# A change to a kernel

A Trainium2 kernel in Tile. Each change is traced through the code before it is run; then its result is given, and at the end why.

## The inputs

From the reference program:

~~~python
D_MODEL = 1024
BATCH = 1
SEQ = 512
DEPTH = 2
DEC_BATCH = 1
DEC_SEQ = 256
PAST_LEN = 128
ATT_HEADS = 4
ATT_QK_DIM = 64
ATT_V_DIM = 128
ATT_WIDTH = ATT_HEADS * ATT_V_DIM
LSTM_HEADS = 4
LSTM_QK_DIM = 64
LSTM_V_DIM = 128
LSTM_WIDTH = LSTM_HEADS * LSTM_V_DIM
MIX_WIDTH = ATT_WIDTH + LSTM_WIDTH
N_GATES = 4 * LSTM_HEADS
COL_WIDTHS = (ATT_HEADS * 2 * ATT_QK_DIM,
              ATT_HEADS * 2 * ATT_QK_DIM,
              ATT_WIDTH,
              LSTM_HEADS * LSTM_QK_DIM,
              LSTM_HEADS * LSTM_QK_DIM,
              LSTM_WIDTH,
              LSTM_WIDTH,
              N_GATES)
IN_WIDTH = 512 + 512 + 512 + 256 + 256 + 512 + 512 + 16
V_COLS = ((1024, 1536), (2048, 2560))
D_FF = 2816
CONV_WIDTH = 3
Q_BLOCK = 128
CHUNK = 128
ALPHA = (2 * DEPTH) ** 0.25
BETA = (8 * DEPTH) ** -0.25
EPS = 1e-5
kernel_name = "hybrid_diffattn_mlstm_encoder"
_drawn_inputs = setup_inputs
def setup_inputs(seed: int = 0) -> dict:
    key = jax.random.key(seed)
    ks = jax.random.split(key, 20)
    f32 = jnp.float32
    nrm = lambda k, shape: jax.random.normal(k, shape, f32)
    col = jnp.arange(IN_WIDTH)
    v_mask = ((col >= V_COLS[0][0]) & (col < V_COLS[0][1])) | ((col >= V_COLS[1][0]) & (col < V_COLS[1][1]))
    col_scale = jnp.where(v_mask, BETA, 1.0).astype(f32)
    w_in = nrm(ks[2], (DEPTH, D_MODEL, IN_WIDTH)) * (D_MODEL ** -0.5) * col_scale
    f_off = jnp.linspace(3.0, 6.0, LSTM_HEADS, dtype=f32)
    zero_h = jnp.zeros((LSTM_HEADS,), f32)
    gate_off = jnp.concatenate([zero_h, f_off, zero_h, f_off])
    gate_bias = gate_off + 0.1 * nrm(ks[3], (DEPTH, N_GATES))
    return {
        "x_prompt": nrm(ks[0], (BATCH, SEQ, D_MODEL)),
        "x_sample": nrm(ks[1], (DEC_BATCH, DEC_SEQ, D_MODEL)),
        "w_in": w_in,
        "gate_bias": gate_bias,
        "lam_q1": 0.1 * nrm(ks[4], (DEPTH, ATT_QK_DIM)),
        "lam_k1": 0.1 * nrm(ks[5], (DEPTH, ATT_QK_DIM)),
        "lam_q2": 0.1 * nrm(ks[6], (DEPTH, ATT_QK_DIM)),
        "lam_k2": 0.1 * nrm(ks[7], (DEPTH, ATT_QK_DIM)),
        "att_norm_g": 1.0 + 0.02 * nrm(ks[8], (DEPTH, ATT_WIDTH)),
        "lstm_norm_g": 1.0 + 0.02 * nrm(ks[9], (DEPTH, LSTM_WIDTH)),
        "w_out": nrm(ks[10], (DEPTH, MIX_WIDTH, D_MODEL)) * (MIX_WIDTH ** -0.5) * BETA,
        "ln1_g": 1.0 + 0.02 * nrm(ks[11], (DEPTH, D_MODEL)),
        "ln1_b": 0.02 * nrm(ks[12], (DEPTH, D_MODEL)),
        "w_gu": nrm(ks[13], (DEPTH, D_MODEL, 2 * D_FF)) * (D_MODEL ** -0.5) * BETA,
        "conv_w": nrm(ks[14], (DEPTH, CONV_WIDTH, D_FF)) * (CONV_WIDTH ** -0.5),
        "conv_b": 0.02 * nrm(ks[15], (DEPTH, D_FF)),
        "w_down": nrm(ks[16], (DEPTH, D_FF, D_MODEL)) * (D_FF ** -0.5) * BETA,
        "ln2_g": 1.0 + 0.02 * nrm(ks[17], (DEPTH, D_MODEL)),
        "ln2_b": 0.02 * nrm(ks[18], (DEPTH, D_MODEL)),
    }
def setup_inputs(seed=0):
    import zlib
    import numpy as np
    out = dict(_drawn_inputs(seed))
    spreads = {}
    factors = {'lam_q1': 4.501,
     'lam_q2': 2.992,
     'lam_k2': 2.793,
     'att_norm_g': 8.0,
     'lstm_norm_g': 8.0,
     'conv_b': 8.0}
    for name, (base, spread) in spreads.items():
        noise = np.random.default_rng([zlib.crc32(name.encode()), seed]).standard_normal(out[name].shape)
        drawn = base * np.exp(spread * noise) if base else spread * noise
        out[name] = __import__('jax').numpy.asarray(drawn.astype(out[name].dtype))
    for name, factor in factors.items():
        out[name] = (out[name] * factor).astype(out[name].dtype)
    return out
~~~

## The kernel

This version passes the check below. Parts that the changes do not touch are left out, as marked.

~~~python
import math
from contextlib import ExitStack
import numpy as np
import concourse.bacc as bacc
import concourse.bass as bass
import concourse.tile as tile
from concourse import mybir
from concourse.bass_utils import run_bass_kernel_spmd
from concourse.masks import make_identity
F32 = mybir.dt.float32
F32R = mybir.dt.float32r
AF = mybir.ActivationFunctionType
ALU = mybir.AluOpType
PSUM = bass.MemoryType.PSUM
DEPTH = 2
SA, SB = 512, 256
T = SA + SB
NT = T // 128
D = 1024
DFF = 2816
NFF = DFF // 128
ALPHA = (2 * DEPTH) ** 0.25
EPS = 1e-5
BIG = 1e30
SEQS = ((0, 2), (2, 6))
FF_GROUPS = ((0, 3), (3, 6), (6, 9), (9, 12), (12, 15), (15, 18), (18, 22))
RING = 4
HALF = T // 2
NSLOT = 12
NRAW = 7
WCOL = 528
LAG = 2
LO_EARLY = 1
class Weights:
    def __init__(self, nc, raw_pool, hl_pool):
        self.nc, self.raw_pool, self.hl_pool = nc, raw_pool, hl_pool
        self.dram, self.blocks = [], []
        self.uses, self.raw, self.hl = {}, {}, {}
        self.n_dma = self.n_conv = self.n_got = self.n_done = 0
        self.diff_pool = None
    def piece(self, ap, n):
        self.dram.append((ap, n))
        j = len(self.dram) - 1
        self.uses[j] = 0
        return j
    def block(self, src, n, dst=None):
        self.blocks.append((src, n, dst))
        for j in self._pieces(src):
            self.uses[j] += 1
    def unit(self, ap, n=1024):
        for i in range(2):
            c = slice(i * n // 2, (i + 1) * n // 2)
            self.block(self.piece(ap[:, c], n // 2), n // 2)
    def _pieces(self, src):
        if not isinstance(src, dict):
            return [src]
        if src.get("planned"):
            return []
        src["planned"] = True
        return self._pieces(src["a"]) + self._pieces(src["b"])
    def _load(self):
        while self.n_dma < len(self.dram) and (self.n_dma < NRAW or self.uses[self.n_dma - NRAW] == 0):
            ap, n = self.dram[self.n_dma]
            t = self.raw_pool.tile([128, WCOL], F32, tag="raw", name=f"raw{self.n_dma}")[:, :n]
            self.nc.sync.dma_start(t, ap)
            self.raw[self.n_dma] = t
            self.n_dma += 1
    def _value(self, src, n):
        if isinstance(src, dict):
            if "tile" not in src:
                a, b = self._value(src["a"], n), self._value(src["b"], n)
                src["tile"] = self.diff_pool.tile([128, 512], F32, tag=src["tag"], name=f"{src['tag']}_{self.n_conv}")
                src["engine"].tensor_tensor(out=src["tile"], in0=a, in1=b, op=ALU.subtract)
                for x in (src["a"], src["b"]):
                    if not isinstance(x, dict):
                        self.uses[x] -= 1
            return src["tile"]
        return self.raw[src]
    def _conv(self, i):
        src, n, dst = self.blocks[i]
        self._load()
        v = self._value(src, n)
        if dst is None:
            h = self.hl_pool.tile([128, WCOL], F32R, tag="wh", name=f"wh{i}")[:, :n]
            l = self.hl_pool.tile([128, WCOL], F32R, tag="wl", name=f"wl{i}")[:, :n]
            self.hl[i] = (h, l)
        else:
            h, l = dst
            v = v.rearrange("p (k t) -> p k t", k=4)
        self.nc.scalar.activation(h, v, AF.Identity)
        self.nc.vector.tensor_tensor(out=l, in0=v, in1=h.bitcast(F32), op=ALU.subtract)
        if not isinstance(src, dict):
            self.uses[src] -= 1
        self._load()
    def pump(self):
        live = sum(1 for j in range(self.n_done, self.n_conv) if self.blocks[j][2] is None)
        while self.n_conv < len(self.blocks):
            if isinstance(self.blocks[self.n_conv][0], dict) and self.diff_pool is None:
                break
            if self.blocks[self.n_conv][2] is None:
                if live >= NSLOT:
                    break
                live += 1
            self._conv(self.n_conv)
            self.n_conv += 1
    def take(self):
        while self.blocks[self.n_got][2] is not None:
            self.n_got += 1
        i = self.n_got
        self.n_got += 1
        return (i,) + self.hl[i]
    def done(self, *blocks):
        for b in blocks:
            self.hl.pop(b[0])
        while self.n_done < self.n_got and self.n_done not in self.hl:
            self.n_done += 1
        self.pump()
def trunk(ctx, nc, tc, d, o, depth=DEPTH):
    V, S, G, PE = nc.vector, nc.scalar, nc.gpsimd, nc.tensor
    X = mybir.AxisListType.X
    cp = ctx.enter_context(tc.tile_pool(name="const", bufs=1))
    wr = ctx.enter_context(tc.tile_pool(name="wraw", bufs=NRAW))
    wh = ctx.enter_context(tc.tile_pool(name="whl", bufs=NSLOT))
    sm = ctx.enter_context(tc.tile_pool(name="small", bufs=4))
    pp = ctx.enter_context(tc.tile_pool(name="psum", bufs=1, space=PSUM))
    banks = {"d": 3, "s": 2, "t": 1, "u": 1, "L": 1}
    def P(tag, name):
        return pp.tile([128, 512], F32, tag=tag, name=name, bufs=banks[tag])
    actA = cp.tile([128, 8, 2, T], F32R, name="actA")
    W = Weights(nc, wr, wh)
    for t in range(NT):
        tok = slice(t * 128, (t + 1) * 128)
        for i in range(2):
            ks = slice(4 * i, 4 * i + 4)
            W.block(W.piece(d["xT"][t, :, i * 512:(i + 1) * 512], 512), 512, (actA[:, ks, 0, tok], actA[:, ks, 1, tok]))
        if t == 0:
            for u in range(4):
                W.unit(d["w_c1"][0, u], 1056)
    ffn_seq = []
    for gi, (f0, f1) in enumerate(FF_GROUPS):
        for f in range(f0, f1):
            ffn_seq.append(("f", f))
            if f == f0 and gi:
                ffn_seq.append(("g", gi - 1))
    ffn_seq.append(("g", len(FF_GROUPS) - 1))
    for l in range(depth):
        if l:
# ... lines 148 to 151 left out
        for h in range(4):
            W.unit(d["w_aq"][l, h])
            W.unit(d["w_ak"][l, h])
            if h in (0, 2):
                for u in range(4):
                    W.unit(d["w_lv" if h == 0 else "w_lo"][l, u])
        for hf in range(2):
            for u in range(4):
                W.unit(d["w_out"][l, hf, u])
        for kind, i in ffn_seq:
            if kind == "f":
                g0, u0, u1, g1 = (W.piece(d[w][l, i, :, p * 512:(p + 1) * 512], 512) for w, p in (("w_g", 0), ("w_u", 0), ("w_u", 1), ("w_g", 1)))
                t1 = {"a": u0, "b": g0, "tag": "T1", "engine": G}
                t2 = {"a": u1, "b": t1, "tag": "T2", "engine": V}
                t3 = {"a": u1, "b": u0, "tag": "T3", "engine": G}
                t4 = {"a": t2, "b": g1, "tag": "T4", "engine": V}
                for src in (g0, t2, g1, t3, t4, t1, u1):
                    W.block(src, 512)
            else:
                f0, f1 = FF_GROUPS[i]
                for hf in range(2):
                    for f in range(f0, f1):
                        W.block(W.piece(d["w_down"][l, f, :, hf * 512:(hf + 1) * 512], 512), 512)
    W.pump()
    ident = cp.tile([128, 128], F32, name="ident")
    make_identity(nc, ident)
    mhalf = cp.tile([128, 8], F32, name="mhalf")
    G.memset(mhalf, -0.5)
    gbias = cp.tile([128, DEPTH, 16], F32, name="gbias")
    nc.sync.dma_start(gbias, d["gate_bias"].partition_broadcast(128))
    attg = cp.tile([128, DEPTH, 4], F32, name="attg")
    nc.sync.dma_start(attg, d["attg"])
    convw = cp.tile([128, DEPTH, NFF, 4], F32, name="convw")
    nc.sync.dma_start(convw, d["conv"])
    nlam = cp.tile([128, DEPTH], F32, name="nlam")
    again = cp.tile([128, DEPTH, 4], F32, name="again")
    with tc.tile_pool(name="lam", bufs=1, reuse_waits="tile") as lm:
        lamv = lm.tile([128, DEPTH, 4, 64], F32, name="lamv")
        nc.sync.dma_start(lamv, d["lam"].partition_broadcast(128))
        lprod = lm.tile([128, DEPTH, 2, 64], F32, name="lprod")
        V.tensor_tensor(out=lprod, in0=lamv[:, :, 0::2, :], in1=lamv[:, :, 1::2, :], op=ALU.mult)
        lsum = sm.tile([128, DEPTH, 2], F32, tag="lsum", name="lsum", bufs=1)
        V.reduce_sum(lsum, lprod, axis=X)
    S.activation(lsum, lsum, AF.Exp)
    V.tensor_tensor(out=nlam, in0=lsum[:, :, 1], in1=lsum[:, :, 0], op=ALU.subtract)
    for l in range(DEPTH):
        li = 0.8 - 0.6 * math.exp(-0.3 * l)
        V.tensor_scalar(nlam[:, l:l + 1], nlam[:, l:l + 1], -li, 1.0, op0=ALU.add, op1=ALU.mult)
        V.tensor_scalar(again[:, l, :], attg[:, l, :], 1.0 - li, math.sqrt(128.0), op0=ALU.mult, op1=ALU.mult)
    def xh(k, t, p):
        return actA[:, k, p, t * 128:(t + 1) * 128]
    PASSES = ((0, 0), (0, 1), (1, 0))
    def tok_major(t, blocks, ps, cols):
        for k, (_, h, l) in enumerate(blocks):
            for i, (a, b) in enumerate(PASSES):
                PE.matmul(ps, xh(k, t, a), (h, l)[b][:, cols], start=k + i == 0, stop=k == 7 and i == 2)
    def feat_major(blocks, psA, psB):
        n = 0
        for k in range(8):
            _, h, l = blocks[k // 4]
            for a, b in PASSES:
                w = (h, l)[a][:, (k % 4) * 128:(k % 4 + 1) * 128]
                PE.matmul(psB, w, actA[:, k, b, 0:SB], start=n == 0, stop=n == 23)
                PE.matmul(psA, w, actA[:, k, b, SB:T], start=n == 0, stop=n == 23)
                n += 1
    def transposed_split(src, name, tag, hi, lo):
        ps = P(tag, name)
        for i in range(4):
            PE.transpose(ps[:, i * 128:(i + 1) * 128], src[:, i * 128:(i + 1) * 128], ident)
        pv = ps.rearrange("p (a b) -> p a b", a=4)
        S.activation(hi, pv, AF.Identity)
        V.tensor_tensor(out=lo, in0=pv, in1=hi.bitcast(F32), op=ALU.subtract)
    for l in range(depth):
        RA = ExitStack()
        ra = RA.enter_context(tc.tile_pool(name=f"ra{l}", bufs=1, reuse_waits="tile", side="right"))
        hq = ra.tile([128, NT, 512], F32, name="hq")
        av = ra.tile([128, NT, 512], F32, name="av")
        sQ = ra.tile([128, 2, T], F32R, name="sQ")
        sK = ra.tile([128, 2, T], F32R, name="sK")
        kL = ra.tile([128, T], F32R, name="kL")
        dneg = ra.tile([128, 896], F32, name="dneg")
        G.iota(dneg, [[-1, 896]], base=384, channel_multiplier=1, allow_small_or_imprecise_dtypes=True)
        V.scalar_tensor_tensor(out=dneg, in0=dneg, scalar=-1.0, in1=dneg, op0=ALU.mult, op1=ALU.min)
        LP = ExitStack()
        lp = LP.enter_context(tc.tile_pool(name=f"lp{l}", bufs=1, reuse_waits="tile"))
        vaug = lp.tile([128, NT, 4, 129], F32, name="vaug")
        gt = lp.tile([128, NT, 2, 2, 4], F32, name="gt")
        cols = lp.tile([128, NT, 4, 8], F32, name="cols")
        aB = lp.tile([128, 2, 2, 6], F32, name="aB")
        ssq = lp.tile([128, NT, 4], F32, name="ssq")
        rsl = lp.tile([128, NT, 4], F32, name="rsl")
        tri = lp.tile([128, 2, 128], F32, name="tri")
# ... lines 244 to 246 left out
        rmask = lp.tile([128, 384], F32, name="rmask")
        G.memset(rmask, 1.0)
        G.memset(rmask[:, ::128], 0.0)
        sel = lp.tile([64, 4, 128], F32, name="sel")
# ... lines 251 to 257 left out
        lstmg = lp.tile([128, 512], F32, name="lstmg")
        nc.sync.dma_start(lstmg, d["lstmg"][l].partition_broadcast(128))
        G.tensor_scalar(lstmg, lstmg, math.sqrt(128.0), 0.0, op0=ALU.mult, op1=ALU.add)
        def dense(tag, evac):
            units = [W.take() for _ in range(8)]
            for t in range(NT):
                p = P("d", f"{tag}{t}")
                tok_major(t, units, p, slice(0, 512))
                evac(t, p)
                yield
            W.done(*units)
        def ev_av(t, p):
            S.copy(av[:, t, :], p)
        def ev_lv(t, p):
            if t == 0:
                G.memset(vaug[:, :, :, 128:129], 1.0)
            V.tensor_copy(vaug[:, t, :, 0:128], p.rearrange("p (h v) -> p h v", h=4))
        def lstm_in():
            units = [W.take() for _ in range(8)]
            for t in range(NT):
                p1, p2 = P("d", f"c1a{t}"), P("d", f"c1b{t}")
                tok_major(t, units, p1[:, :272], slice(0, 272))
                tok_major(t, units, p2[:, :256], slice(272, 528))
                S.copy(hq[:, t, 0:256], p1[:, 0:256])
                V.tensor_tensor(out=gt[:, t].rearrange("p a b c -> p (a b c)"), in0=p1[:, 256:272], in1=gbias[:, l, :], op=ALU.add)
                S.activation(hq[:, t, 256:512], p2[:, :256], AF.Identity, scale=0.125)
                yield
            W.done(*units)
        def gates():
            GP = ExitStack()
            gp = GP.enter_context(tc.tile_pool(name=f"gp{l}", bufs=1, reuse_waits="tile"))
            f = gt[:, :, :, 1, :]
            g1 = gp.tile([128, NT, 2, 4], F32, name="g1")
            g2 = gp.tile([128, NT, 2, 4], F32, name="g2")
            g3 = gp.tile([128, NT, 2, 4], F32, name="g3")
            V.tensor_scalar(g1, f, 0.0, 1.0, op0=ALU.min, op1=ALU.mult)
            V.tensor_scalar(g2, f, 0.0, 1.0, op0=ALU.max, op1=ALU.mult)
            V.tensor_tensor(out=g1, in0=g1, in1=g2, op=ALU.subtract)
            S.activation(g1, g1, AF.Exp)
            V.tensor_scalar(g2, g1, 1.0, 1.0, op0=ALU.add, op1=ALU.mult)
            S.activation(g3, g2, AF.Ln)
            gs = gp.tile([128, NT, 2, 2, 32], F32, name="gs")
            G.memset(gs, 0.0)
            V.tensor_copy(gs[:, :, 0, :, 0:4], gt[:, :, :, 0, :])
            V.scalar_tensor_tensor(out=g1.rearrange("p a b c -> p (a b c)"), in0=g2.rearrange("p a b c -> p (a b c)"), scalar=-1.0,
                                   in1=g1.rearrange("p a b c -> p (a b c)"), op0=ALU.add, op1=ALU.subtract)
            V.reciprocal(g2, g2)
            V.tensor_tensor(out=g1, in0=g1, in1=g2, op=ALU.mult)
            V.tensor_tensor(out=g3, in0=g3, in1=g1, op=ALU.subtract)
            V.tensor_scalar(g1, f, 0.0, 1.0, op0=ALU.min, op1=ALU.mult)
            V.tensor_tensor(out=gs[:, :, 1, :, 0:4], in0=g1, in1=g3, op=ALU.subtract)
            ig = gp.tile([64, T], F32, name="ig")
            lf = gp.tile([64, T], F32, name="lf")
            mo = gp.tile([64, T], F32, name="mo")
            bc = gp.tile([64, T], F32, name="bc")
            t1 = gp.tile([128, T], F32, name="t1")
            t2 = gp.tile([128, T], F32, name="t2")
            mpe = gp.tile([64, 2, 6], F32, name="mpe")
            ae = gp.tile([64, 6], F32, name="ae")
# ... lines 317 to 324 left out
            def rev(ap, a, b):
                return ap[:, b - 1:a - 1 if a else None:-1]
            for a, b in ((0, 384), (384, 768)):
                V.tensor_tensor_scan(bc[0:32, a:b], rmask[0:32, :], lf[0:32, a:b], 0.0, op0=ALU.mult, op1=ALU.add)
# ... lines 329 to 338 left out
            V.tensor_copy(mp[32:64, 2:5], mo[32:64, 384::128])
            V.tensor_copy(t2[0:64, :], mo)
            mr = lf
            V.tensor_tensor(out=mr, in0=mo, in1=bc, op=ALU.subtract)
            nc.sync.dma_start(d["scr_m"][l, 0:4], mr[0:4])
            nc.sync.dma_start(d["scr_m"][l, 4:8], mr[32:36])
# ... lines 345 to 347 left out
            def v6(ap):
                return ap.rearrange("p (a b) -> p a b", a=6)
# ... lines 350 to 372 left out
        def lstm_states(lc):
# ... lines 374 to 378 left out
            for step in range(3):
                for di, ch in chains:
# ... lines 381 to 383 left out
                    ke = lc.tile([128, 4, 64], F32, tag="ke", name=f"ke{c}{di}", bufs=2)
# ... lines 385 to 390 left out
                    cs = lc.tile([128, 2, 129], F32, tag="cst", name=f"cst{nxt}{di}", bufs=8)
# ... lines 392 to 400 left out
        def lstm_decay(lc, c):
            tok = slice(c * 128, (c + 1) * 128)
            pt = lc.tile([128, 2, 4, 128], F32, tag="pt", name=f"pt{c}", bufs=2)
# ... lines 404 to 411 left out
            qkt = lc.tile([128, 4, 128], F32, tag="qkt", name=f"qkt{c}", bufs=2)
            S.copy(qkt, ps.rearrange("p (a b) -> p a b", a=4))
            pts[c] = pt, qkt
        def lstm_out(lc, c):
# ... lines 416 to 429 left out
            qet = lc.tile([128, 4, 128], F32, tag="qet", name=f"qet{c}", bufs=1)
            ps = P("t", f"qeT{c}")
            for di in dirs:
                qe = lc.tile([128, 4, 64], F32, tag="qe", name=f"qe{c}{di}", bufs=2)
# ... lines 434 to 442 left out
            for h in range(4):
# ... lines 444 to 451 left out
                den = sm.tile([128, 2], F32, tag="den", name=f"den{c}{h}")
# ... lines 453 to 458 left out
                jk = lc.tile([128, 128], F32, tag="jk", name=f"jk{c}{h}", bufs=2)
# ... lines 460 to 468 left out
        def att_in(h):
# ... lines 470 to 473 left out
            for ui, uu in ((0, uq), (1, uk)):
# ... lines 475 to 478 left out
                for ps, tk in ((pBu, slice(0, SB)), (pA, slice(SB, T))):
                    if ui == 0:
                        S.activation(sQ[lo_, 0, tk], ps[lo_], AF.Identity, scale=qs)
                        S.activation(sQ[hi_, 1, tk], ps[hi_], AF.Identity, scale=qs)
                        V.scalar_tensor_tensor(out=sQ[hi_, 0, tk], in0=ps[lo_], scalar=qs, in1=sQ[lo_, 0, tk].bitcast(F32), op0=ALU.mult, op1=ALU.subtract)
                        V.scalar_tensor_tensor(out=sQ[lo_, 1, tk], in0=ps[hi_], scalar=qs, in1=sQ[hi_, 1, tk].bitcast(F32), op0=ALU.mult, op1=ALU.subtract)
                    else:
                        S.copy(sK[lo_, 0, tk], ps[lo_])
                        S.copy(sK[hi_, 1, tk], ps[hi_])
                        S.copy(sK[hi_, 0, tk], ps[lo_])
                        S.copy(sK[lo_, 1, tk], ps[hi_])
                        V.tensor_tensor(out=kL[lo_, tk], in0=ps[lo_], in1=sK[lo_, 0, tk].bitcast(F32), op=ALU.subtract)
                        V.tensor_tensor(out=kL[hi_, tk], in0=ps[hi_], in1=sK[hi_, 1, tk].bitcast(F32), op=ALU.subtract)
        def att(h):
            slope = 2.0 ** (-8.0 * (h + 1) / 4)
            for s0, s1 in SEQS:
                nq = s1 - s0
                n = nq * 128
                keys = slice(s0 * 128, s1 * 128)
                pu = P("u", f"u{h}{s0}")
                ssu = sm.tile([128, 4], F32, tag="ssu", name=f"ssu{h}{s0}")
                sm0 = sm.tile([128, 4], F32, tag="sm0", name=f"sm0{h}{s0}")
                for qt in range(nq):
                    qtok = slice((s0 + qt) * 128, (s0 + qt + 1) * 128)
                    tp = ra.tile([128, 2, 512], F32, tag="tp", name=f"tp{h}{s0}{qt}", bufs=2)
                    mn = sm.tile([128, 2], F32, tag="mn", name=f"mn{h}{s0}{qt}")
                    cc = sm.tile([128, 1], F32, tag="cc", name=f"cc{h}{s0}{qt}")
                    for c in range(2):
                        ps = P("s", f"s{h}{s0}{qt}{c}")
                        r = slice(c * 64, (c + 1) * 64)
                        PE.matmul(ps[:, :n], sQ[:, c, qtok], sK[:, c, keys], start=True, stop=False)
                        PE.matmul(ps[:, :n], sQ[r, c, qtok], kL[r, keys], start=False, stop=True)
                        V.tensor_tensor_reduce(out=tp[:, c, :n], in0=ps[:, :n], in1=dneg[:, 384 - 128 * qt:384 - 128 * qt + n], scale=-slope, scalar=3e38,
                                               op0=ALU.add, op1=ALU.min, accum_out=mn[:, c:c + 1])
                    for c in range(2):
                        S.activation(tp[:, c, :n], tp[:, c, :n], AF.Exp, bias=mn[:, c:c + 1], scale=-1.0, accum_out=sm0[:, qt:qt + 1] if c == 0 else cc)
                    V.reciprocal(cc, cc)
                    V.scalar_tensor_tensor(out=cc, in0=sm0[:, qt:qt + 1], scalar=nlam[:, l:l + 1], in1=cc, op0=ALU.mult, op1=ALU.mult)
# ... lines 517 to 520 left out
                    aT = ra.tile([128, 512], F32, tag="aT", name=f"aT{h}{s0}{qt}", bufs=2)
# ... lines 522 to 524 left out
                    jk = ra.tile([128, 128], F32, tag="jk", name=f"jka{h}{s0}{qt}", bufs=1)
# ... lines 526 to 530 left out
                ao = ra.tile([128, 512], F32, tag="aT", name=f"ao{h}{s0}", bufs=2)
# ... lines 532 to 534 left out
                for qt in range(nq):
                    PE.transpose(pt_[:, qt * 128:(qt + 1) * 128], ao[:, qt * 128:(qt + 1) * 128], ident)
                S.activation(av[:, s0:s1, h * 128:(h + 1) * 128], pt_[:, :n].rearrange("p (a b) -> p a b", b=128), AF.Identity, scale=again[:, l, h:h + 1])
        def weave(*gens):
            live = [[0, n, i, g] for i, (g, n) in enumerate(gens)]
            while live:
                e = min(live, key=lambda e: ((e[0] + 0.5) / e[1], e[2]))
                e[0] += 1
                if next(e[3], live) is live:
                    live.remove(e)
        def chain(*gens):
            for g in gens:
                yield from g
        weave((lstm_in(), 7))
        weave((gates(), 8), (dense("av", ev_av), 7))
        CPX = ExitStack()
        lc = CPX.enter_context(tc.tile_pool(name=f"lc{l}", bufs=1, reuse_waits="tile"))
# ... lines 552 to 556 left out
        def ev_lo(t, p):
            e = ra.tile([128, 512], F32, tag="sg", name=f"sg{t}", bufs=1)
            S.activation(e, p, AF.Exp, scale=-1.0)
            V.tensor_scalar(e, e, 1.0, 1.0, op0=ALU.add, op1=ALU.mult)
            V.reciprocal(e, e)
            V.tensor_tensor(out=hq[:, t, :], in0=e, in1=hq[:, t, :], op=ALU.mult)
        lo = dense("lo", ev_lo)
        def outs_and_lo():
            for c in range(2, NT):
                yield from lstm_out(lc, c)
                if c - 2 < LO_EARLY:
                    next(lo)
                    yield
# ... lines 570 to 572 left out
        LB = ExitStack()
        lb = LB.enter_context(tc.tile_pool(name=f"lb{l}", bufs=1, reuse_waits="tile"))
        actB = lb.tile([128, 8, 2, T], F32R, name="actB")
        def split_att(h):
            src = av[:, :, h * 128:(h + 1) * 128]
            hi, lo = (actB[:, h, i, :].rearrange("p (t q) -> p t q", t=NT) for i in range(2))
            for a, b in SEQS:
                S.copy(hi[:, a:b], src[:, a:b])
                V.tensor_tensor(out=lo[:, a:b], in0=src[:, a:b], in1=hi[:, a:b].bitcast(F32), op=ALU.subtract)
            yield
        def split_lstm():
            for t in range(NT):
                if t >= LO_EARLY:
                    next(lo)
                    yield
                tok = slice(t * 128, (t + 1) * 128)
                transposed_split(hq[:, t, :], f"loT{t}", "L", actB[:, 4:8, 0, tok], actB[:, 4:8, 1, tok])
                yield
            next(lo, None)
# ... lines 592 to 595 left out
        DF = ExitStack()
        W.diff_pool = df = DF.enter_context(tc.tile_pool(name=f"df{l}", bufs=1, reuse_waits="tile"))
        RB = ExitStack()
        rb = RB.enter_context(tc.tile_pool(name=f"rb{l}", bufs=1, reuse_waits="tile", side="right"))
        acc = rb.tile([128, NT, 1024], F32, name="acc")
        xres = d["x"] if l == 0 else d["scr_x"]
        for t in range(NT):
            nc.sync.dma_start(acc[:, t, :], xres[t * 128:(t + 1) * 128])
        LN = ExitStack()
        lnp = LN.enter_context(tc.tile_pool(name=f"ln1{l}", bufs=1, reuse_waits="tile", side="right"))
        ln = {"g": lnp.tile([128, 1024], F32, name="lng"), "b": lnp.tile([128, 1024], F32, name="lnb")}
        nc.sync.dma_start(ln["g"], d["ln1_g"][l].partition_broadcast(128))
        nc.sync.dma_start(ln["b"], d["ln1_b"][l].partition_broadcast(128))
        stats = {}
        def half_stats(t, hf, nm):
            if hf == 0:
                stats[t] = sm.tile([128, 2, 6], F32, tag="bs", name=f"bs{nm}{t}", bufs=NT)
            V.bn_stats(stats[t][:, hf, :], acc[:, t, hf * 512:(hf + 1) * 512])
        def layer_norm(t, nm, parts=1):
            mv = sm.tile([128, 2], F32, tag="mv", name=f"mv{nm}{t}")
            rs = sm.tile([128, 1], F32, tag="rs", name=f"rs{nm}{t}")
            V.bn_aggr(mv, stats.pop(t))
            G.tensor_scalar(rs, mv[:, 1:2], EPS, 1.0, op0=ALU.add, op1=ALU.mult)
            G.tensor_tensor(out=rs, in0=rs, in1=mhalf[:, 0:1], op=ALU.pow)
            n = 1024 // parts
            cs = [slice(i * n, (i + 1) * n) for i in range(parts)]
            for c in cs:
                V.scalar_tensor_tensor(out=acc[:, t, c], in0=acc[:, t, c], scalar=mv[:, 0:1], in1=ln["g"][:, c], op0=ALU.subtract, op1=ALU.mult)
            for c in cs:
                V.scalar_tensor_tensor(out=acc[:, t, c], in0=acc[:, t, c], scalar=rs, in1=ln["b"][:, c], op0=ALU.mult, op1=ALU.add)
        def to_actA(t, nm):
            tok = slice(t * 128, (t + 1) * 128)
            for i in range(2):
                transposed_split(acc[:, t, i * 512:(i + 1) * 512], f"{nm}T{t}{i}", "tu"[i], actA[:, 4 * i:4 * i + 4, 0, tok], actA[:, 4 * i:4 * i + 4, 1, tok])
        S1, S2, S3 = actB[:, 0:4, :, 0:HALF], actB[:, 4:8, :, 0:HALF], actB[:, 0:4, :, HALF:T]
        A11, A12, A22, S4 = actA[:, 0:4, :, 0:HALF], actA[:, 4:8, :, 0:HALF], actA[:, 4:8, :, HALF:T], actA[:, 0:4, :, HALF:T]
        def to_strassen(t):
            j = t % 3
            tok = slice(j * 128, (j + 1) * 128)
            y0, y1 = acc[:, t, 0:512], acc[:, t, 512:1024]
            if t < 3:
                todo = [(A11, y0), (A12, y1)]
            else:
                x0, x1 = acc[:, j, 0:512], acc[:, j, 512:1024]
                E = V if t == NT - 1 else G
                s1, s2, s3, s4 = (df.tile([128, 512], F32, tag=f"T{i}", name=f"S{i}_{t}") for i in (1, 2, 3, 4))
                E.tensor_tensor(out=s1, in0=y0, in1=y1, op=ALU.add)
                E.tensor_tensor(out=s2, in0=s1, in1=x0, op=ALU.subtract)
                E.tensor_tensor(out=s3, in0=x0, in1=y0, op=ALU.subtract)
                E.tensor_tensor(out=s4, in0=x1, in1=s2, op=ALU.subtract)
                todo = [(S2, s2), (S3, s3), (A22, y1), (S4, s4), (S1, s1)]
            for i, (dst, src) in enumerate(todo):
                transposed_split(src, f"y{l}T{t}{i}", "tu"[i % 2], dst[:, :, 0, tok], dst[:, :, 1, tok])
        for hf in range(2):
            units = [W.take() for _ in range(8)]
            for t in range(NT):
                p = P("d", f"wo{hf}{t}")
                for k, (_, wh_, wl_) in enumerate(units):
                    for i, (a, b) in enumerate(PASSES):
                        PE.matmul(p, actB[:, k, a, t * 128:(t + 1) * 128], (wh_, wl_)[b], start=k + i == 0, stop=k == 7 and i == 2)
                z = acc[:, t, hf * 512:(hf + 1) * 512]
                if t == NT - 1:
                    W.done(*units)
                V.scalar_tensor_tensor(out=z, in0=z, scalar=ALPHA, in1=p, op0=ALU.mult, op1=ALU.add)
                half_stats(t, hf, f"a{l}")
                if hf:
                    layer_norm(t, f"a{l}")
                    if t >= LAG:
                        to_strassen(t - LAG)
        for t in range(NT - LAG, NT):
            to_strassen(t)
        LN.close()
        RG = ExitStack()
        ring = RG.enter_context(tc.tile_pool(name=f"rg{l}", bufs=1, reuse_waits="tile", side="right")).tile([128, 2, 2, T], F32R, name="ring")
        FT = ExitStack()
        ft = FT.enter_context(tc.tile_pool(name=f"ft{l}", bufs=1, reuse_waits="tile"))
        def hm_half(s, part, half):
            return actB[:, 4 + 2 * s + half, part, HALF:T] if s < 2 else ring[:, s - 2, part, half * HALF:(half + 1) * HALF]
        tags = "dddssL"
        n_bank = [0]
        def bank(name):
            n_bank[0] += 1
            return P(tags[(n_bank[0] - 1) % 6], name)[:, 0:HALF]
        def product(ps, x):
            blk = W.take()
            for k in range(4):
                for i, (a, b) in enumerate(PASSES):
                    PE.matmul(ps, blk[1 + a][:, k * 128:(k + 1) * 128], x[:, k, b, :], start=k + i == 0, stop=k == 3 and i == 2)
            W.done(blk)
        def ff_tile(f):
            w0, w1, w2, cb = (convw[:, l, f, i:i + 1] for i in range(4))
            g = ft.tile([128, T], F32, tag="g", name=f"g{f}")
            up = ft.tile([128, T], F32, tag="up", name=f"up{f}")
            c = ft.tile([128, T], F32, tag="c", name=f"c{f}")
            m1, u2, u3, u4 = (ft.tile([128, HALF], F32, tag=t, name=f"{t}_{f}") for t in ("m1", "u2", "u3", "u4"))
            lo_, hi_ = slice(0, HALF), slice(HALF, T)
            p1 = bank(f"p1_{f}")
            product(p1, A11)
            S.copy(m1, p1)
            p6 = bank(f"p6_{f}")
            product(p6, S2)
            V.tensor_tensor(out=u2, in0=p6, in1=m1, op=ALU.add)
            p2 = bank(f"p2_{f}")
            product(p2, A12)
            V.tensor_tensor(out=g[:, lo_], in0=p2, in1=m1, op=ALU.add)
            p7 = bank(f"p7_{f}")
            product(p7, S3)
            V.tensor_tensor(out=u3, in0=p7, in1=u2, op=ALU.add)
            p4 = bank(f"p4_{f}")
            product(p4, A22)
            V.scalar_tensor_tensor(out=g[:, hi_], in0=p4, scalar=-1.0, in1=u3, op0=ALU.mult, op1=ALU.add)
            p5 = bank(f"p5_{f}")
            product(p5, S1)
            V.tensor_tensor(out=u4, in0=p5, in1=u2, op=ALU.add)
            V.tensor_tensor(out=up[:, hi_], in0=p5, in1=u3, op=ALU.add)
            p3 = bank(f"p3_{f}")
            product(p3, S4)
            V.tensor_tensor(out=up[:, lo_], in0=p3, in1=u4, op=ALU.add)
            S.activation(c, g, AF.Identity, bias=cb, scale=w1)
            for a, b in ((0, SB), (SB, T)):
                V.scalar_tensor_tensor(out=c[:, a + 1:b], in0=g[:, a:b - 1], scalar=w0, in1=c[:, a + 1:b], op0=ALU.mult, op1=ALU.add)
                V.scalar_tensor_tensor(out=c[:, a:b - 1], in0=g[:, a + 1:b], scalar=w2, in1=c[:, a:b - 1], op0=ALU.mult, op1=ALU.add)
            S.activation(c, c, AF.Gelu)
            V.tensor_tensor(out=up, in0=up, in1=c, op=ALU.mult)
            s = f % RING
            for half, sl in ((0, lo_), (1, hi_)):
                hi, lo = hm_half(s, 0, half), hm_half(s, 1, half)
                S.activation(hi, up[:, sl], AF.Identity)
                V.tensor_tensor(out=lo, in0=up[:, sl], in1=hi.bitcast(F32), op=ALU.subtract)
        def down(gi):
            f0, f1 = FF_GROUPS[gi]
            last = gi == len(FF_GROUPS) - 1
            nf = f1 - f0
            if last:
                us = [[W.take() for _ in range(nf)] for _ in range(2)]
            for hf, t in ([(hf, t) for t in range(NT) for hf in range(2)] if last else [(hf, t) for hf in range(2) for t in range(NT)]):
                if last:
                    units = us[hf]
                elif t == 0:
                    units = [W.take() for _ in range(nf)]
                p = P("d" if last else "tu"[(hf * NT + t) % 2], f"dn{gi}{hf}{t}")
                for k, (_, wh_, wl_) in enumerate(units):
                    for i, (a, b) in enumerate(PASSES):
                        x = hm_half((f0 + k) % RING, a, t // 3)[:, (t % 3) * 128:(t % 3 + 1) * 128]
                        PE.matmul(p, x, (wh_, wl_)[b], start=k + i == 0, stop=k == nf - 1 and i == 2)
                z = acc[:, t, hf * 512:(hf + 1) * 512]
                if t == NT - 1 and (hf or not last):
                    W.done(*(us[0] + us[1] if last else units))
                if gi == 0:
                    V.scalar_tensor_tensor(out=z, in0=z, scalar=ALPHA, in1=p, op0=ALU.mult, op1=ALU.add)
                else:
                    V.tensor_tensor(out=z, in0=z, in1=p, op=ALU.add)
                if last:
                    half_stats(t, hf, f"b{l}")
                if last and hf:
                    final = l == depth - 1
                    parts = 4 if final and t == NT - 1 else 1
                    layer_norm(t, f"b{l}", parts)
                    rows = slice(t * 128, (t + 1) * 128)
                    if not final:
                        nc.sync.dma_start(d["scr_x"][rows], acc[:, t, :])
                        if t >= LAG:
                            to_actA(t - LAG, f"x{l}")
                    else:
                        dst = o["out_1_dram"][rows] if t < SB // 128 else o["out_0_dram"][t * 128 - SB:t * 128 - SB + 128]
                        for i in range(parts):
                            c = slice(i * 1024 // parts, (i + 1) * 1024 // parts)
                            (nc.sync, nc.scalar)[i % 2].dma_start(dst[:, c], acc[:, t, c])
        for kind, i in ffn_seq[:-1]:
            if kind == "f":
                ff_tile(i)
            else:
                down(i)
        FT.close()
        W.diff_pool = None
        DF.close()
        LN2 = ExitStack()
        lnp = LN2.enter_context(tc.tile_pool(name=f"ln2{l}", bufs=1, reuse_waits="tile"))
        ln = {"g": lnp.tile([128, 1024], F32, name="lng2"), "b": lnp.tile([128, 1024], F32, name="lnb2")}
        nc.sync.dma_start(ln["g"], d["ln2_g"][l].partition_broadcast(128))
        nc.sync.dma_start(ln["b"], d["ln2_b"][l].partition_broadcast(128))
        down(len(FF_GROUPS) - 1)
        if l < depth - 1:
            for t in range(NT - LAG, NT):
                to_actA(t, f"x{l}")
        LN2.close()
# ... lines 782 to 784 left out
def _layout(x_prompt, x_sample, w_in, gate_bias, lam_q1, lam_k1, lam_q2, lam_k2, att_norm_g, lstm_norm_g, w_out,
# ... lines 786 to 788 left out
    L = w_in.shape[0]
    def rows2(w):
        k, n = w.shape[1:]
        return c(w.reshape(L, k // 256, 2, 128, n).transpose(0, 1, 3, 2, 4)).reshape(L, k // 256, 128, 2 * n)
    def halves(w):
        return c(np.stack([rows2(w[:, :, :512]), rows2(w[:, :, 512:])], axis=1))
    def colblocks(w):
        m = w.shape[2] // 128
        return c(w.reshape(L, 8, 128, m, 128).transpose(0, 3, 2, 1, 4)).reshape(L, m, 128, 1024)
    a = {
        "x": c(x),
# ... lines 800 to 809 left out
        "w_down": c(w_down).reshape(L, NFF, 128, 1024),
        "gate_bias": c(gate_bias),
        "lam": c(np.stack([lam_q1, lam_k1, lam_q2, lam_k2], axis=1)),
        "attg": c(att_norm_g.reshape(L, 4, 128).transpose(2, 0, 1)),
        "lstmg": c(lstm_norm_g),
        "conv": c(np.concatenate([conv_w, conv_b[:, None]], axis=1).reshape(L, 4, NFF, 128).transpose(3, 0, 2, 1)),
        "ln1_g": c(ln1_g), "ln1_b": c(ln1_b), "ln2_g": c(ln2_g), "ln2_b": c(ln2_b),
    }
    return a
def build(arrays, depth=DEPTH):
    nc = bacc.Bacc("TRN2", target_bir_lowering=False, num_devices=1, dynamic_dma_scratch_size=1024)
    d = {k: nc.dram_tensor(f"in_{k}_dram", v.shape, F32, kind="ExternalInput").ap() for k, v in arrays.items()}
    o = {"out_0_dram": nc.dram_tensor("out_0_dram", (SA, D), F32, kind="ExternalOutput").ap(),
         "out_1_dram": nc.dram_tensor("out_1_dram", (SB, D), F32, kind="ExternalOutput").ap()}
    d["scr_m"] = nc.dram_tensor("scr_m", (DEPTH, 8, T), F32, kind="Internal").ap()
    d["scr_x"] = nc.dram_tensor("scr_x", (T, D), F32, kind="Internal").ap()
    with tile.TileContext(nc) as tc:
        with ExitStack() as ctx:
            trunk(ctx, nc, tc, d, o, depth)
    return nc
def kernel(**inputs):
    arrays = _layout(**{k: np.asarray(v) for k, v in inputs.items()})
    nc = build(arrays)
    r = run_bass_kernel_spmd(nc, [{f"in_{k}_dram": v for k, v in arrays.items()}], core_ids=[0])
    return (r.results[0]["out_0_dram"][None], r.results[0]["out_1_dram"][None])
~~~

## The check

Each version is built for the chip and then run in the instruction-level simulator with its race detector on. The run must end, and the outputs must be finite and agree with the reference within bounds. A version can fail by a data race, a semaphore race, a deadlock, NaN or inf, wrong values, a read of memory that it has not written, or a refusal by the build. The simulator fills memory that was never written with NaN and refuses most reads of bytes that still belong to an earlier tile. Tile gives a tile its slot at its first write; tiles of one tag take their slots in the order in which the code first writes them, while other ready work may be reordered; a deadlock over slots is found when the kernel is built.

## Change 1, to the kernel above

~~~diff
--- before.py
+++ after.py
@@ -31,6 +31,7 @@
 WCOL = 528
 LAG = 2
 LO_EARLY = 1
+TTAGS = 'tu'
 class Weights:
     def __init__(self, nc, raw_pool, hl_pool):
         self.nc, self.raw_pool, self.hl_pool = nc, raw_pool, hl_pool
@@ -165,7 +166,7 @@
                 t2 = {"a": u1, "b": t1, "tag": "T2", "engine": V}
                 t3 = {"a": u1, "b": u0, "tag": "T3", "engine": G}
                 t4 = {"a": t2, "b": g1, "tag": "T4", "engine": V}
-                for src in (g0, t2, g1, t3, t4, t1, u1):
+                for src in (g0, g1, t4, t2, t3, t1, u1):
                     W.block(src, 512)
             else:
                 f0, f1 = FF_GROUPS[i]
@@ -178,16 +179,16 @@
     mhalf = cp.tile([128, 8], F32, name="mhalf")
     G.memset(mhalf, -0.5)
     gbias = cp.tile([128, DEPTH, 16], F32, name="gbias")
-    nc.sync.dma_start(gbias, d["gate_bias"].partition_broadcast(128))
+    nc.scalar.dma_start(gbias, d["gate_bias"].partition_broadcast(128))
     attg = cp.tile([128, DEPTH, 4], F32, name="attg")
-    nc.sync.dma_start(attg, d["attg"])
+    nc.scalar.dma_start(attg, d["attg"])
     convw = cp.tile([128, DEPTH, NFF, 4], F32, name="convw")
-    nc.sync.dma_start(convw, d["conv"])
+    nc.scalar.dma_start(convw, d["conv"])
     nlam = cp.tile([128, DEPTH], F32, name="nlam")
     again = cp.tile([128, DEPTH, 4], F32, name="again")
     with tc.tile_pool(name="lam", bufs=1, reuse_waits="tile") as lm:
         lamv = lm.tile([128, DEPTH, 4, 64], F32, name="lamv")
-        nc.sync.dma_start(lamv, d["lam"].partition_broadcast(128))
+        nc.scalar.dma_start(lamv, d["lam"].partition_broadcast(128))
         lprod = lm.tile([128, DEPTH, 2, 64], F32, name="lprod")
         V.tensor_tensor(out=lprod, in0=lamv[:, :, 0::2, :], in1=lamv[:, :, 1::2, :], op=ALU.mult)
         lsum = sm.tile([128, DEPTH, 2], F32, tag="lsum", name="lsum", bufs=1)
@@ -629,23 +630,24 @@
                 transposed_split(acc[:, t, i * 512:(i + 1) * 512], f"{nm}T{t}{i}", "tu"[i], actA[:, 4 * i:4 * i + 4, 0, tok], actA[:, 4 * i:4 * i + 4, 1, tok])
         S1, S2, S3 = actB[:, 0:4, :, 0:HALF], actB[:, 4:8, :, 0:HALF], actB[:, 0:4, :, HALF:T]
         A11, A12, A22, S4 = actA[:, 0:4, :, 0:HALF], actA[:, 4:8, :, 0:HALF], actA[:, 4:8, :, HALF:T], actA[:, 0:4, :, HALF:T]
-        def to_strassen(t):
-            j = t % 3
-            tok = slice(j * 128, (j + 1) * 128)
+        todo = {}
+        def combine(t):
             y0, y1 = acc[:, t, 0:512], acc[:, t, 512:1024]
             if t < 3:
-                todo = [(A11, y0), (A12, y1)]
-            else:
-                x0, x1 = acc[:, j, 0:512], acc[:, j, 512:1024]
-                E = V if t == NT - 1 else G
-                s1, s2, s3, s4 = (df.tile([128, 512], F32, tag=f"T{i}", name=f"S{i}_{t}") for i in (1, 2, 3, 4))
-                E.tensor_tensor(out=s1, in0=y0, in1=y1, op=ALU.add)
-                E.tensor_tensor(out=s2, in0=s1, in1=x0, op=ALU.subtract)
-                E.tensor_tensor(out=s3, in0=x0, in1=y0, op=ALU.subtract)
-                E.tensor_tensor(out=s4, in0=x1, in1=s2, op=ALU.subtract)
-                todo = [(S2, s2), (S3, s3), (A22, y1), (S4, s4), (S1, s1)]
-            for i, (dst, src) in enumerate(todo):
-                transposed_split(src, f"y{l}T{t}{i}", "tu"[i % 2], dst[:, :, 0, tok], dst[:, :, 1, tok])
+                todo[t] = [(A11, y0), (A12, y1)]
+                return
+            x0, x1 = acc[:, t - 3, 0:512], acc[:, t - 3, 512:1024]
+            E = V if t == NT - 1 else G
+            s1, s2, s3, s4 = (df.tile([128, 512], F32, tag=f"T{i}", name=f"S{i}_{t}") for i in (1, 2, 3, 4))
+            E.tensor_tensor(out=s1, in0=y0, in1=y1, op=ALU.add)
+            E.tensor_tensor(out=s2, in0=s1, in1=x0, op=ALU.subtract)
+            E.tensor_tensor(out=s3, in0=x0, in1=y0, op=ALU.subtract)
+            E.tensor_tensor(out=s4, in0=x1, in1=s2, op=ALU.subtract)
+            todo[t] = [(A22, y1), (S2, s2), (S3, s3), (S1, s1), (S4, s4)]
+        def to_strassen(t):
+            tok = slice((t % 3) * 128, (t % 3 + 1) * 128)
+            for i, (dst, src) in enumerate(todo.pop(t)):
+                transposed_split(src, f"y{l}T{t}{i}", TTAGS[i % len(TTAGS)], dst[:, :, 0, tok], dst[:, :, 1, tok])
         for hf in range(2):
             units = [W.take() for _ in range(8)]
             for t in range(NT):
@@ -654,16 +656,19 @@
                     for i, (a, b) in enumerate(PASSES):
                         PE.matmul(p, actB[:, k, a, t * 128:(t + 1) * 128], (wh_, wl_)[b], start=k + i == 0, stop=k == 7 and i == 2)
                 z = acc[:, t, hf * 512:(hf + 1) * 512]
-                if t == NT - 1:
-                    W.done(*units)
                 V.scalar_tensor_tensor(out=z, in0=z, scalar=ALPHA, in1=p, op0=ALU.mult, op1=ALU.add)
                 half_stats(t, hf, f"a{l}")
                 if hf:
                     layer_norm(t, f"a{l}")
+                    combine(t)
                     if t >= LAG:
                         to_strassen(t - LAG)
-        for t in range(NT - LAG, NT):
+                elif t == NT - 1:
+                    W.done(*units)
+        for t in range(NT - LAG, NT - 1):
             to_strassen(t)
+        W.done(*units)
+        to_strassen(NT - 1)
         LN.close()
         RG = ExitStack()
         ring = RG.enter_context(tc.tile_pool(name=f"rg{l}", bufs=1, reuse_waits="tile", side="right")).tile([128, 2, 2, T], F32R, name="ring")
@@ -692,17 +697,17 @@
             p1 = bank(f"p1_{f}")
             product(p1, A11)
             S.copy(m1, p1)
+            p2 = bank(f"p2_{f}")
+            product(p2, A12)
+            V.tensor_tensor(out=g[:, lo_], in0=p2, in1=m1, op=ALU.add)
+            p4 = bank(f"p4_{f}")
+            product(p4, A22)
             p6 = bank(f"p6_{f}")
             product(p6, S2)
             V.tensor_tensor(out=u2, in0=p6, in1=m1, op=ALU.add)
-            p2 = bank(f"p2_{f}")
-            product(p2, A12)
-            V.tensor_tensor(out=g[:, lo_], in0=p2, in1=m1, op=ALU.add)
             p7 = bank(f"p7_{f}")
             product(p7, S3)
             V.tensor_tensor(out=u3, in0=p7, in1=u2, op=ALU.add)
-            p4 = bank(f"p4_{f}")
-            product(p4, A22)
             V.scalar_tensor_tensor(out=g[:, hi_], in0=p4, scalar=-1.0, in1=u3, op0=ALU.mult, op1=ALU.add)
             p5 = bank(f"p5_{f}")
             product(p5, S1)
~~~

### Trace

1. The diff, hunk by hunk.
- Hunk 1: adds `TTAGS = 'tu'`, PSUM tags t and u.
- Hunk 2: weight block order per FFN tile becomes `(g0, g1, t4, t2, t3, t1, u1)`; touches raw slots (NRAW 7), `wh`/`wl` (NSLOT 12), `df` tags T1 to T4.
- Hunk 3: DMAs of `gbias`, `attg`, `convw`, `lamv` move from `nc.sync` to `nc.scalar`.
- Hunk 4: `to_strassen` is split into `combine(t)`, which writes s1..s4 in `df` tags T1..T4, and `to_strassen(t)`, which reads them; the transposes are reordered.
- Hunk 5: `combine(t)` follows `layer_norm(t)` directly; `to_strassen` keeps lag 2; `W.done(*units)` for hf=1 moves to just before `to_strassen(NT - 1)`.
- Hunk 6: products are reordered to p1, p2, p4, p6, p7, p5, p3; PSUM tags "dddssL".

2. Hunk 1. `TTAGS[i % len(TTAGS)]` equals `"tu"[i % 2]`. Same banks as before.

3. Hunks 2 and 6, pairing. Do the blocks still meet the right activations? Old pairs: g0-A11, t2-S2, g1-A12, t3-S3, t4-A22, t1-S1, u1-S4. New `W.take()` order: p1 A11 gets g0, p2 A12 gets g1, p4 A22 gets t4, p6 S2 gets t2, p7 S3 gets t3, p5 S1 gets t1, p3 S4 gets u1. All seven pairs are identical.

4. Hunk 2, use counts and raw slots. `_pieces` for the new order: g0 gives g0=1; g1 gives g1=1; t4 expands t2 (u1=1, then t1: u0=1, g0=2) and g1=2; t2 is `planned`; t3 gives u1=2, u0=2; t1 is planned; u1 gives u1=3. Decrements: g0 by its conversion and t1, g1 by its conversion and t4, u0 by t1 and t3, u1 by t2, t3 and its conversion. They match. Pieces are still numbered g0, u0, u1, g1 = p..p+3. Converting g1 second needs `self.raw[p+3]`, loaded once `uses[p-4] == 0`; every earlier piece belongs to blocks already converted, so `_load` has reached it. `_value(t4)` creates T1, T2, T4 in dependency order.

5. Hunk 6, PSUM. p4 now stays live until `V.scalar_tensor_tensor(out=g[:, hi_], in0=p4 ...)`, after p6 and p7. For f=0: p1 d, p2 d, p4 d, p6 s, p7 s, p5 L, p3 d. For f=1: d, d, s, s, L, d, d. For f=3: p1 s, p2 s, p4 L, p6 d, p7 d. p4, p6 and p7 are three consecutive entries of a six-bank cycle, so neither p6 nor p7 asks for p4's slot. `m1` is written before p2's and p6's adds, `u3` before the `g[:, hi_]` line.

6. Hunk 3. Plain float32 copies with no cast. The Trainium skill, "DMA: Bandwidth & Descriptors", states that a DMA issued from ACT is HWDGE just like one from SP. The destinations are tiles whose readers Tile orders after the DMA; `lprod` still follows `lamv` in the code.

7. Hunk 4, values. `x0, x1 = acc[:, t - 3, ...]` equals `acc[:, j]` for t=3,4,5. Those rows were normalised on trips 0,1,2. The four formulas and the destination pairs are unchanged. For t<3 `todo` holds views of `acc`, which nothing rewrites before `down`.

8. Hunks 4 and 5, slots of T1..T4. The pool is `tc.tile_pool(name=f"df{l}", bufs=1, ...)` and `df.tile([128, 512], F32, tag=f"T{i}", ...)` passes no `bufs`, so each tag has one slot. Program order for hf=1:
- t=0,1: `combine` only records views.
- t=2: combine(2), to_strassen(0).
- t=3: matmuls of wo13, combine(3) writes S1_3..S4_3, to_strassen(1).
- t=4: matmuls of wo14, combine(4) writes S1_4..S4_4, to_strassen(2).
- t=5: matmuls of wo15, combine(5) writes S1_5..S4_5, to_strassen(3).
- tail: `range(4, 5)` gives to_strassen(4), then `W.done`, then to_strassen(5).
S1_4's write stands before S1_3's readers in the text. Is that a cycle? S1_4 needs the slot; the slot is freed after the transposes of to_strassen(3). Other ready work may be reordered, so the question is what those transposes depend on.

9. Dependencies of to_strassen(3). It reads s1..s4 of t=3 and `acc[:, 3]`, takes PSUM t and u (one bank each, previous users from to_strassen(2), freed by their S and V reads), and writes `S2 = actB[:, 4:8, :, 0:HALF]` at tok 0:128, `S3 = actB[:, 0:4, :, HALF:T]` at columns 384:512, S1 at 0:128, and `actA`. The overwritten `actB` columns are read by the wo matmuls for t=0 and t=3 (and all wo matmuls up to wo15 if tracking is per tile). Those matmuls need a d bank, freed by `V.scalar_tensor_tensor(out=z ...)`, which does not use s-tiles. combine(4) and combine(5) only read `acc` and write their s-tiles, and nothing in to_strassen(3) reads those. So to_strassen(3) can finish without S1_4. First-write order per tag is S_3, S_4, S_5, and for PSUM t: the y3 tiles, y4 tiles, y5 tiles. y4's S2 transpose needs s2_4, which needs s1_4 and slot T1, freed only after y3's S1 transpose (i=3, tag u). In to_strassen(4): i=0 A22 tag t, i=1 S2 tag u. y4's first u tile comes after y3's last u tile, and y4's first t tile after y3's i=4. No y3 tile stands behind a y4 tile. The chain 3, 4, 5 has no cycle.

10. Do weight differences compete for T1..T4? The hf=0 `W.done` now comes after `half_stats` at t=5 instead of before the z update. Its `pump` frees 8 slots: live are wo hf=1's 8 blocks plus up to 4 FFN blocks, g0, g1, t4, t2. So T1, T2, T4 of f=0 are written before S_3; t1's own conversion is the sixth block. Step 11 follows this.

11. The T1 tile of f=0 is created at the hf=0 `W.done` at the latest (in the old order too, via t2). It is cached in `src["tile"]` and read again when block t1 is converted into `wh`/`wl`. With live capped at 12 and 8 held by the hf=1 units, only four FFN blocks convert; t3 and t1 come at the hf=1 `W.done`. So T1_f0 holds the single T1 slot until that conversion. The passing code has the same hold: its `W.done` at t=5 converted t1 before to_strassen(3) wrote S1_3. The conversion writes `wh` tiles 6th in FFN order, needing a slot freed by the hf=1 units, released after wo15's matmuls. Those need no s-tile (step 9). T1_f0 is thus freed after wo15, and S1_3 can be written then.

12. T3 is the remaining tag. In the old order the fourth block was t3, and t4's tile was made at the t=5 `W.done`, before S4_3. Now T3_f0 is first written at the tail `W.done`, after S3_3, S3_4 and S3_5 in the code, so it queues behind S3_5. Its conversion writes the fifth FFN `wh`/`wl` tiles; t1's conversion writes the sixth of the same tags, which must be first written after the fifth. The cycle: S1_3 needs T1_f0 released; that needs the t1 conversion; that follows the t3 conversion in tag order; that needs T3_f0; that needs S3_5, S3_4, S3_3 released in turn. S3_3's transpose is i=2 on tag t, behind only A22, so S3_3 frees. S3_4 is written, and its transpose is y4's i=2 on tag t, behind y3's i=4 (S4), which needs s4_3, from s2_3, from s1_3. s1_3 is the blocked write, so the cycle is closed.

13. Weighing. Pairings, counts, DMAs and FFN banks close. The slot cycle of step 12 follows from printed lines, given that left-out lines 592 to 595 add no extra blocks between w_out and the FFN plan, which the planning loop shows. It holds on every schedule and is a slot deadlock, so the build should report it in layer 0 before any simulation.

Verdict before the run: it deadlocks (chance of passing: 4 in 100).

### Result

The version deadlocked.

~~~text
DeadlockException: Deadlock detected!
Tile raw85_4015 (needed by I-4016, InstDMACopy from kernel.py::66) is waiting for a slot of tag 'raw' of pool 'wraw' (bufs=7); all of that tag's slots are held by raw77_3410, raw78_3416, raw80_3621, raw81_3627, raw82_3633, raw83_3653, raw84_4005.
Tile S1_3_3809 (needed by I-3813, InstTensorTensor from kernel.py::642) is waiting for a slot of tag 'T1' of pool 'df0' (bufs=1); all of that tag's slots are held by T1_78_3643.
Tile S3_5_3923 (needed by I-3927, InstTensorTensor from kernel.py::644) is waiting for a slot of tag 'T3' of pool 'df0' (bufs=1); all of that tag's slots are held by S3_4_3867.
If the tiles on a line above must be live at the same time, raise bufs= for their tag or give some of them another tag.
  line 837, in kernel: nc = build(arrays)
  line 831, in build: with tile.TileContext(nc) as tc:
~~~

## Trying a fix

Step 12 found it: `S1_3` waits for `T1_78`, whose `t1` conversion follows `t3`, whose T3 tile queues behind `S3_5`; `raw85` waits behind `raw77` and `raw78`, which `t3` reads. The S tiles need slots apart from the weight differences; `lnp` closes before `ft` and `ring` take space.

~~~diff
--- before.py
+++ after.py
@@ -639,5 +639,5 @@
             x0, x1 = acc[:, t - 3, 0:512], acc[:, t - 3, 512:1024]
             E = V if t == NT - 1 else G
-            s1, s2, s3, s4 = (df.tile([128, 512], F32, tag=f"T{i}", name=f"S{i}_{t}") for i in (1, 2, 3, 4))
+            s1, s2, s3, s4 = (lnp.tile([128, 512], F32, tag=f"T{i}", name=f"S{i}_{t}") for i in (1, 2, 3, 4))
             E.tensor_tensor(out=s1, in0=y0, in1=y1, op=ALU.add)
             E.tensor_tensor(out=s2, in0=s1, in1=x0, op=ALU.subtract)
~~~

The S tiles then queue only among themselves, in the order 3, 4, 5, and the weight differences only among theirs, so neither chain needs the other. The space risk is small: `lnp` grows from 8192 to 16384 bytes per partition, below the 27648 bytes that `ft` and `ring` take in the same region later. Both pools must then wait for the S tiles' last reads, which precede them in the code. A second fault hidden in the FFN order remains possible. Chance of passing: 88 in 100.

The patched version passed the check.

The run confirms that separate slots remove the cycle in the build and that the check passes; the patched version was not run on a chip. The patch cures the fault and keeps every part of the change, though no run tested a hunk alone. It gives up 8192 bytes per partition while `lnp` is open. The forecast's "Both pools must then wait for the S tiles' last reads" goes too far: `ring` shares the right side with `lnp`, but `ft` is on the left and waits only where the layout makes them overlap. A block order that keeps both t4 and t3 among the first four FFN blocks, with the products in the same order, might also serve, but no run tested it. With t4 fifth, as in the old order, its T4 tile would queue behind `S4_5` in the same way.

## Why change 1 failed

The deciding rule is Tile's: tiles of one tag are first written in code order, and a slot passes on only after its holder's last use. `df.tile(...)` gave the Strassen sums and the weight differences the same single-slot tags.

In the kernel before the change t3 was the fourth FFN block, so its difference was written at the hf=0 `W.done`. The hf=1 `W.done` stood before any sum, so the t1 of f=0 was converted first as well.

On a chip. The build stops while the instructions are being ordered, so no program exists and nothing reaches a chip.

The trace in hindsight. Step 12 decided it, and both `df0` lines of the message fit its cycle.

Step 11 ends falsely: "T1_f0 is thus freed after wo15, and S1_3 can be written then". t1's conversion also follows t3's, which waits on T3; step 12 corrects this.

The use counts of step 4 (g0 2, g1 2, u0 2, u1 3) and the bank sequences of step 5 recount correctly. Step 9's finding that the chain 3, 4, 5 has no cycle of its own agrees with the passing run, where the sums share slots only with each other. The condition in step 13 holds: the printed planning loop puts the FFN blocks directly after the `w_out` units.

To carry over. When a change moves a prefetch call or otherwise reorders the first writes of tiles that share a tag's slots, list the first-write order of every tag involved, PSUM and weight tags included. Then follow each slot holder's last reader through those orders and look for a cycle.
